# A change to a kernel

A Trainium2 kernel in Tile for eight cores. Each change is traced through the code before it is run; then its result is given, and at the end why.

## The inputs

From the reference program:

~~~python
D_MODEL = 1024
BATCH = 1
SEQ = 1024
DEPTH = 1
CONV_WIDTH = D_MODEL // 2
CONV_KERNEL = 31
N_HEADS = 8
HEAD_DIM = 64
ATT_WIDTH = N_HEADS * HEAD_DIM
N_BRANCH = 2
D_FF = -(-8 * D_MODEL // (3 * 256)) * 256
IN_COLS = 2 * CONV_WIDTH + 3 * ATT_WIDTH + N_BRANCH * D_MODEL
Q_BLOCK = 128
EPS = 1e-6
kernel_name = "hybrid_conformer_stickbreaking_block"
_drawn_inputs = setup_float32
def setup_float32(seed: int = 0) -> dict:
    key = jax.random.key(0)
    ks = jax.random.split(key, 20)
    D = D_MODEL
    return {
        "x": _normal(ks[0], (BATCH, SEQ, D), 1.0),
        "c": _normal(ks[1], (BATCH, D), 1.0),
        "ada_w": _normal(ks[2], (DEPTH, D, 6 * D), D ** -0.5),
        "ada_b": _normal(ks[3], (DEPTH, 6 * D), 0.02),
        "pre_mix_g": 1.0 + _normal(ks[4], (DEPTH, D), 0.02),
        "post_mix_g": 1.0 + _normal(ks[5], (DEPTH, D), 0.02),
        "pre_ffn_g": 1.0 + _normal(ks[6], (DEPTH, D), 0.02),
        "post_ffn_g": 1.0 + _normal(ks[7], (DEPTH, D), 0.02),
        "w_in": _normal(ks[8], (DEPTH, D, IN_COLS), D ** -0.5),
        "conv_w": _normal(ks[9], (DEPTH, CONV_KERNEL, CONV_WIDTH), CONV_KERNEL ** -0.5),
        "conv_b": _normal(ks[10], (DEPTH, CONV_WIDTH), 0.02),
        "conv_ln_g": 1.0 + _normal(ks[11], (DEPTH, CONV_WIDTH), 0.02),
        "conv_ln_b": _normal(ks[12], (DEPTH, CONV_WIDTH), 0.02),
        "w_conv_out": _normal(ks[13], (DEPTH, CONV_WIDTH, D), CONV_WIDTH ** -0.5),
        "w_att_out": _normal(ks[14], (DEPTH, ATT_WIDTH, D), ATT_WIDTH ** -0.5),
        "w_o": _normal(ks[15], (DEPTH, D, D), D ** -0.5),
        "w_ffn_in": _normal(ks[16], (DEPTH, D, 2 * D_FF), D ** -0.5),
        "w_ffn_out": _normal(ks[17], (DEPTH, D_FF, D), D_FF ** -0.5),
    }
def setup_float32(seed=0):
    import zlib
    import numpy as np
    out = dict(_drawn_inputs(seed))
    spreads = {}
    factors = {'pre_mix_g': 4.644,
     'post_mix_g': 4.761,
     'pre_ffn_g': 4.712,
     'post_ffn_g': 23.298,
     'conv_b': 6.61,
     'conv_ln_g': 25.892,
     'conv_ln_b': 26.178}
    for name, (base, spread) in spreads.items():
        noise = np.random.default_rng([zlib.crc32(name.encode()), seed]).standard_normal(out[name].shape)
        drawn = base * np.exp(spread * noise) if base else spread * noise
        out[name] = __import__('jax').numpy.asarray(drawn.astype(out[name].dtype))
    for name, factor in factors.items():
        out[name] = (out[name] * factor).astype(out[name].dtype)
    return out
def setup_inputs():
    return {k: jnp.asarray(v).astype(jnp.bfloat16) for k, v in setup_float32(0).items()}
~~~

## The kernel

This version passes the check below. Lines that stand in the diff are not repeated here, as marked.

~~~python
from contextlib import ExitStack
from concourse import bass, mybir
from concourse.alu_op_type import AluOpType as ALU
from concourse.masks import make_identity
AF = mybir.ActivationFunctionType
BF = mybir.dt.bfloat16
F32 = mybir.dt.float32
I32 = mybir.dt.int32
# ... lines 9 to 16 stand in the diff
    pe, dve, act, pool_e, sp = nc.tensor, nc.vector, nc.scalar, nc.gpsimd, nc.sync
    SYNC = mybir.DependencyInfo(mybir.DependencyClass.Sync, mybir.DependencyReason.DATA)
    sb = es.enter_context(tc.sbuf_pool(name="sb", bufs=1))
    ps = es.enter_context(tc.psum_pool(name="ps", bufs=1))
    def T(name, shape, dt=BF, pool=None, **kw):
# ... lines 22 to 37 stand in the diff
    def bc(dst, src, **kw):
        i = nsem[0]
        nsem[0] += 1
        inc = cc.remote_dma_broadcast_einops(dst, src, remote_sem=cc.sems[i], **kw)
# ... lines 42 to 278 stand in the diff
        p = P([128, 512], tag="sm", bufs=1)
        for d in range(2):
# ... lines 281 to 350 stand in the diff
            a = T(f"aS{m}", [128, 512], pool=lp, tag=f"aS{m}", bufs=1)
# ... lines 352 to 378 stand in the diff
~~~

## The check

Each version is built for the chip and then run in the instruction-level simulator with its race detector on. The run must end, and the outputs must be finite and agree with the reference within bounds. A version can fail by a data race, a semaphore race, a deadlock, NaN or inf, wrong values, a read of memory that it has not written, or a refusal by the build. The simulator fills memory that was never written with NaN and refuses most reads of bytes that still belong to an earlier tile. Tile gives a tile its slot at its first write; tiles of one tag take their slots in the order in which the code first writes them, while other ready work may be reordered; a deadlock over slots is found when the kernel is built.

## Change 1, to the kernel above

~~~diff
--- before.py
+++ after.py
@@ -9,8 +9,9 @@
 GR = [list(range(8))]
 EPS = 1e-6
 NEG = -239616.0
+ALLC = ("core_a", "core_b", "hbm")
 def input_shard_spec():
-    return {}
+    return {"ada_w": (None, ALLC, None), "c": (None, ALLC)}
 def kernel(tc, ins, outs):
     nc = tc.nc
     es = ExitStack()
@@ -22,16 +23,15 @@
         return (pool or sb).tile(shape, dt, name=name, **kw)
     def P(shape, dt=F32, tag="mm", bufs=4, name=None):
         return ps.tile(shape, dt, name=name or tag, tag=tag, bufs=bufs)
-    mod1 = T("mod1", [128, 8, 2], F32)
-    mod2 = T("mod2", [128, 8, 4], F32)
+    mod1 = T("mod1", [128, 8, 16], F32)
+    mod2 = T("mod2", [128, 8, 32], F32)
     hA = [T(f"hA{h}", [128, 8, 8, 64]) for h in range(2)]
     h2A = [T(f"h2A{h}", [128, 8, 8, 64]) for h in range(2)]
     gR = [[T(f"gR{h}{i}", [128, 8, 64]) for i in range(2)] for h in range(2)]
     cR = [T(f"cR{h}", [128, 4, 64]) for h in range(2)]
     oR = [T(f"oR{h}", [128, 4, 64]) for h in range(2)]
     aR = [T(f"aR{h}", [128, 22, 64]) for h in range(2)]
-    FD = [nc.dram_tensor(f"FD{h}", [8, 128, 512], BF) for h in range(2)]
-    dsts = [mod1[:], mod2[:]] + [t[:] for t in hA + h2A + cR + oR + aR] + [t[:] for g in gR for t in g] + [t[:, :, :] for t in FD]
+    dsts = [mod1[:], mod2[:]] + [t[:] for t in hA + h2A + cR + oR + aR] + [t[:] for g in gR for t in g]
     NS = 24
     cc = es.enter_context(tc.collective(replica_groups=GR, shared_outs=dsts, sems=NS))
     nsem = [0]
@@ -42,237 +42,366 @@
         cc.wait_inc(cc.sems[i], inc, acquire=[dst])
     early = tc.sbuf_pool(name="early", bufs=1)
     ep = early.__enter__()
+    es.enter_context(tc.manual_schedule())
+    warm = T("warm", [128, 512])
+    dve.memset(warm[:], 0.0)
+    act.activation(warm[:, 0:1], warm[:, 0:1], AF.Sigmoid)
+    c1 = T("c1", [1, 128])
+    sp.dma_start(out=c1[:], in_=ins["c"][:, :])
+    ada1 = T("ada1", [128, 2048], pool=ep)
+    sp.dma_start(out=ada1[:], in_=ins["ada_w"][0][:, 0:2048])
     pid = sp.partition_id()
-    c8 = T("c8", [8, 128])
-    sp.dma_start(out=c8[:], in_=ins["c"][0].rearrange("(k p) -> k p", p=128))
-    ada1 = T("ada1", [128, 8, 256], pool=ep)
-    sp.dma_start(out=ada1[:], in_=ins["ada_w"][0].rearrange("(k p) c -> p k c", p=128)[:, :, bass.ds(pid * 256, 256)])
-    xh = [T(f"xh{h}", [128, 512]) for h in range(2)]
-    for h in range(2):
-        for d in range(2):
-            sp.dma_start(out=xh[h][64 * d:64 * d + 64, :], in_=ins["x"][0][bass.ds(pid * 64 + h * 512, 64), d * 512:(d + 1) * 512])
+    xh = T("xh", [128, 2, 512])
+    for d in range(2):
+        sp.dma_start(out=xh[64 * d:64 * d + 64], in_=ins["x"][0].rearrange("(h t) c -> t h c", h=2)[bass.ds(pid * 64, 64), :, d * 512:(d + 1) * 512])
     prm = T("prm", [128, 128])
     dve.memset(prm[:], 0.0)
-    sp.dma_start(out=prm[0:48, :], in_=ins["ada_b"][0].rearrange("(k p) -> k p", p=128))
+    act.dma_start(out=prm[0:48, :], in_=ins["ada_b"][0].rearrange("(k p) -> k p", p=128))
     for i, n in enumerate(["pre_mix_g", "post_mix_g", "pre_ffn_g", "post_ffn_g"]):
-        sp.dma_start(out=prm[48 + 8 * i:56 + 8 * i, :], in_=ins[n][0].rearrange("(k p) -> k p", p=128))
+        act.dma_start(out=prm[48 + 8 * i:56 + 8 * i, :], in_=ins[n][0].rearrange("(k p) -> k p", p=128))
     W = ins["w_in"][0].rearrange("(k p) c -> p k c", p=128)
     wi = T("wi", [128, 8, 576], pool=ep)
-    for i, base in ((0, 1024), (1, 1536), (2, 2048), (3, 0), (4, 512)):
-        sp.dma_start(out=wi[:, :, 64 * i:64 * i + 64], in_=W[:, :, bass.ds(pid * 64 + base, 64)])
-    for i, base in enumerate((2560, 3584)):
-        sp.dma_start(out=wi[:, :, 320 + 128 * i:448 + 128 * i], in_=W[:, :, bass.ds(pid * 128 + base, 128)])
-    for i, n in enumerate(["conv_ln_g", "conv_ln_b"]):
-        for f in range(4):
-            sp.dma_start(out=prm[80 + 4 * i + f:81 + 4 * i + f, :].rearrange("o (r p) -> o r p", r=8),
-                         in_=ins[n].rearrange("o (r f p) -> o f r p", f=4, p=16)[:, f])
-    for i in range(2):
-        sp.dma_start(out=prm[88:89, 64 * i:64 * i + 64], in_=ins["conv_b"][0:1, bass.ds(pid * 64, 64)])
-    cw = T("cw", [16, 2, 64])
-    dve.memset(cw[:], 0.0)
-    sp.dma_start(out=cw[0:15], in_=ins["conv_w"][0].rearrange("t c -> t c")[0:30].rearrange("(i two) c -> i two c", two=2)[:, :, bass.ds(pid * 64, 64)])
-    sp.dma_start(out=cw[15:16, 0, :], in_=ins["conv_w"][0][30:31, bass.ds(pid * 64, 64)])
-    ada2 = T("ada2", [128, 8, 512], pool=ep)
+    WSEG = ((1024, 64, 0), (1536, 64, 64), (2048, 64, 128), (0, 64, 192), (512, 64, 256), (2560, 128, 320), (3584, 128, 448))
+    def load_w(i):
+        base, n, o = WSEG[i]
+        return sp.dma_start(out=wi[:, :, o:o + n], in_=W[:, :, bass.ds(pid * n + base, n)])
+    def gate(dma, key):
+        tc.add_manual_dep(dma.ins, marks[key].ins.name, SYNC, reason="pace")
+    marks = {}
     ident = T("ident", [128, 128])
     make_identity(nc, ident[:])
-    identf = T("identf", [64, 64], F32)
-    dve.tensor_copy(identf[:], ident[0:64, 0:64])
+    mask = T("mask", [128, 128])
+    pool_e.memset(mask[:], NEG)
+    pool_e.affine_select(out=mask[:], in_=mask[:], compare_op=ALU.is_ge, fill=0.0, base=0, pattern=[[1, 128]], channel_multiplier=-1)
     id2 = T("id2", [128, 64])
     dve.tensor_tensor(id2[:], ident[:, 0:64], ident[:, 64:128], ALU.add)
     pairM = T("pairM", [128, 2, 64], F32)
     dve.tensor_copy(pairM[:], id2[:].unsqueeze(1).to_broadcast([128, 2, 64]))
-    zer = T("zer", [128, 1024])
-    dve.memset(zer[:], 0.0)
-    mask = T("mask", [128, 128])
-    dve.memset(mask[:], NEG)
-    pool_e.affine_select(out=mask[:], in_=mask[:], compare_op=ALU.is_ge, fill=0.0, base=0, pattern=[[1, 128]], channel_multiplier=-1)
     ones = T("ones", [128, 128])
     dve.memset(ones[:], 1.0)
     onesd = T("onesd", [128, 128])
     dve.memset(onesd[:], 1.0 / 512)
-    def rsqrt_col(ss, p, n):
-        v = T("rv", [128, 1], F32, tag="rv", bufs=4)
-        w = T("rw", [128, 1], F32, tag="rw", bufs=4)
-        y = T("ry", [128, 1], F32, tag="ry", bufs=4)
-        t = T("rt", [128, 1], F32, tag="rt", bufs=4)
-        dve.tensor_scalar(v[:p], ss, 1.0 / n, EPS, ALU.mult, ALU.add)
-        dve.tensor_scalar(w[:p], v[:p], -0.5, 0.0, ALU.mult, ALU.add)
-        dve.tensor_scalar(y[:p].bitcast(I32), v[:p].bitcast(I32), -0.5, 1597463007.0, ALU.mult, ALU.add)
+    identf = T("identf", [64, 64], F32)
+    pool_e.tensor_copy(identf[:], ident[0:64, 0:64])
+    zer = T("zer", [128, 1024])
+    pool_e.memset(zer[:], 0.0)
+    U2 = T("U2", [128, 1056])
+    pool_e.memset(U2[:], 0.0)
+    Rb = [T(f"Rb{i}", [128, 1032]) for i in range(2)]
+    for r in Rb:
+        pool_e.memset(r[:], 1.0)
+    def rsqrt_cols(ss, p, n, m=1):
+        w = T("rw", [128, 2], F32, tag="rw", bufs=4)
+        y = T("ry", [128, 2], F32, tag="ry", bufs=4)
+        t = T("rt", [128, 2], F32, tag="rt", bufs=4)
+        w, y, t = w[:p, 0:m], y[:p, 0:m], t[:p, 0:m]
+        dve.tensor_scalar(w, ss, -0.5 / n, -0.5 * EPS, ALU.mult, ALU.add)
+        dve.tensor_scalar(y.bitcast(I32), w.bitcast(I32), -0.5, 519526879.0, ALU.mult, ALU.add)
         for _ in range(2):
-            dve.scalar_tensor_tensor(t[:p], y[:p], w[:p], y[:p], ALU.mult, ALU.mult)
-            dve.scalar_tensor_tensor(y[:p], t[:p], 1.5, y[:p], ALU.add, ALU.mult)
+            if m == 1:
+                dve.scalar_tensor_tensor(t, y, w, y, ALU.mult, ALU.mult)
+            else:
+                dve.tensor_tensor(t, y, y, ALU.mult)
+                dve.tensor_tensor(t, t, w, ALU.mult)
+            dve.scalar_tensor_tensor(y, t, 1.5, y, ALU.add, ALU.mult)
         return y
-    junk = [T(f"junk{i}", [128, 512]) for i in range(2)]
-    jn = [0]
-    def row_rstd(src, n=1024):
-        ss = T("ss", [128, 1], F32, tag="ss", bufs=4)
-        jn[0] ^= 1
-        act.activation(junk[jn[0]][:], src, AF.Square, accum_out=ss[:])
+    junk = T("junk", [128, 512])
+    def sq_sum(src, ss):
+        act.activation(junk[:], src, AF.Square, accum_out=ss)
+    def pair_rstd(ss, m=1):
         sm = P([128, 8], tag="sm", bufs=1)
-        pe.matmul(sm[:, 0:1], lhsT=pairM[:].rearrange("p a b -> p (a b)"), rhs=ss[:], start=True, stop=True)
-        return rsqrt_col(sm[:, 0:1], 128, n)
-    def to_T(xs, A, B, dst):
+        pe.matmul(sm[:, 0:m], lhsT=pairM[:].rearrange("p a b -> p (a b)"), rhs=ss, start=True, stop=True)
+        return rsqrt_cols(sm[:, 0:m], 128, 1024, m)
+    def to_T(xs):
         tr = P([128, 4, 2, 64], BF, tag="tr", bufs=1)
         for kk in range(4):
             pe.transpose(tr[:, kk].rearrange("p d t -> p (d t)"), xs[:, kk * 128:(kk + 1) * 128], ident[:])
-        tmp = T("tTmp", [128, 2, 4, 64], F32, tag="tTmp", bufs=1)
-        dve.tensor_tensor(tmp[:], tr[:].rearrange("p k d t -> p d k t"),
+        return tr
+    def affine_T(tr, A, B, dst):
+        tmp = T("tTmp", [128, 2, 4, 64], tag="tTmp", bufs=1)
+        dve.tensor_tensor(tmp[:], tr.rearrange("p k d t -> p d k t"),
                           A.rearrange("p (d k) -> p d k", d=2).unsqueeze(3).to_broadcast([128, 2, 4, 64]), ALU.mult)
-        dve.tensor_tensor(dst.rearrange("p (d k) t -> p d k t", d=2), tmp[:],
-                          B.rearrange("p (d k) -> p d k", d=2).unsqueeze(3).to_broadcast([128, 2, 4, 64]), ALU.add)
-    cps = P([128, 8], BF, tag="sm", bufs=1)
-    pe.transpose(cps[:], c8[:], ident[0:8, 0:8])
-    csg = T("csg", [128, 8], F32)
-    act.activation(csg[:], cps[:], AF.Sigmoid)
-    cT = T("cT", [128, 8])
-    dve.tensor_tensor(cT[:], cps[:], csg[:], ALU.mult)
+        return dve.tensor_tensor(dst.rearrange("p (d k) t -> p d k t", d=2), tmp[:],
+                                 B.rearrange("p (d k) -> p d k", d=2).unsqueeze(3).to_broadcast([128, 2, 4, 64]), ALU.add)
+    cps = P([128, 2], BF, tag="sm", bufs=1)
+    pe.transpose(cps[:, 0:1], c1[:], ident[0:1, 0:1])
+    csg = T("csg", [128, 1], F32)
+    act.activation(csg[:], cps[:, 0:1], AF.Sigmoid)
+    cT = T("cT", [128, 1])
+    dve.tensor_tensor(cT[:], cps[:, 0:1], csg[:], ALU.mult)
     def modvec(ada, nch, dst, nm):
-        mp = P([128, 8], tag="sm", bufs=1)
+        mp = P([128, 32], tag="sm", bufs=1)
         for j in range(nch):
-            for k in range(8):
-                pe.matmul(mp[:, j:j + 1], lhsT=ada[:, k, j * 128:(j + 1) * 128], rhs=cT[:, k:k + 1], start=k == 0, stop=k == 7)
+            pe.matmul(mp[:, j:j + 1], lhsT=ada[:, j * 128:(j + 1) * 128], rhs=cT[:], start=True, stop=True)
         m = T(nm, [128, nch], F32)
-        dve.tensor_copy(m[:], mp[:, 0:nch])
+        marks[nm] = dve.tensor_copy(m[:], mp[:, 0:nch])
         bc(dst[:], m[:], repeat="R p f -> S p R f")
-    modvec(ada1, 2, mod1, "mo1")
-    xs1 = []
+    def modsum(src, o, n):
+        dve.tensor_reduce(md[:, o:o + n], src[:].rearrange("p r m -> p m r"), mybir.AxisListType.X, ALU.add)
+        dve.tensor_tensor(md[:, o:o + n], md[:, o:o + n], pT[:, o:o + n], ALU.add)
+    modvec(ada1, 16, mod1, "mo1")
+    load_w(0)
+    load_w(1)
+    pps = P([128, 128], BF, tag="ys", bufs=1)
+    pe.transpose(pps[:], prm[:], ident[:])
+    pT = T("pT", [128, 96], F32)
+    dve.tensor_copy(pT[:], pps[:, 0:96])
+    ssx = T("ssx", [128, 2], F32)
     for h in range(2):
-        rs = row_rstd(xh[h][:])
+        sq_sum(xh[:, h, :], ssx[:, h:h + 1])
+    rs = pair_rstd(ssx[:], 2)
+    trx = []
+    for h in range(2):
         xs = T(f"xs1{h}", [128, 512], pool=ep)
-        dve.tensor_scalar(xs[:], xh[h][:], rs[:], 0.0, ALU.mult, ALU.add)
-        xs1.append(xs)
-    pps = P([128, 128], BF, tag="sm", bufs=1)
-    pe.transpose(pps[:], prm[:], ident[:])
-    pT = T("pT", [128, 128], F32)
-    dve.tensor_copy(pT[:], pps[:])
+        dve.tensor_scalar(xs[:], xh[:, h, :], rs[:, h:h + 1], 0.0, ALU.mult, ALU.add)
+        tr = to_T(xs)
+        t = T(f"xT{h}", [128, 4, 2, 64], pool=ep)
+        act.activation(t[:], tr[:], AF.Copy)
+        trx.append(t)
+    for i in (2, 3, 4):
+        gate(load_w(i), "mo1")
     md = T("md", [128, 48], F32)
-    dve.tensor_tensor(md[:, 0:16], mod1[:].rearrange("p r j -> p (r j)"), pT[:, 0:16], ALU.add)
+    modsum(mod1, 0, 16)
     A1 = T("A1", [128, 8], F32)
     dve.scalar_tensor_tensor(A1[:], md[:, 8:16], 1.0, pT[:, 48:56], ALU.add, ALU.mult)
     for h in range(2):
         ht = T(f"hT{h}", [128, 8, 64])
-        to_T(xs1[h][:], A1[:], md[:, 0:8], ht[:])
+        marks["hT", h] = affine_T(trx[h][:], A1[:], md[:, 0:8], ht[:])
         bc(hA[h][:], ht[:], repeat="R p k t -> S p R k t")
-    cwp = P([128, 16], BF, tag="sm", bufs=1)
-    pe.transpose(cwp[:], cw[:].rearrange("i a c -> i (a c)"), ident[0:16, 0:16])
-    cwT = T("cwT", [128, 16])
+    for i in (5, 6):
+        gate(load_w(i), ("hT", 1))
+    pr2 = T("pr2", [16, 128])
+    dve.memset(pr2[:], 0.0)
+    for i, n in enumerate(["conv_ln_g", "conv_ln_b"]):
+        for f in range(4):
+            act.dma_start(out=pr2[4 * i + f:4 * i + f + 1, :].rearrange("o (r p) -> o r p", r=8),
+                          in_=ins[n].rearrange("o (r f p) -> o f r p", f=4, p=16)[:, f])
+    for i in range(2):
+        sp.dma_start(out=pr2[8:9, 64 * i:64 * i + 64], in_=ins["conv_b"][0:1, bass.ds(pid * 64, 64)])
+    cw = T("cw", [16, 2, 64])
+    dve.memset(cw[:], 0.0)
+    sp.dma_start(out=cw[0:15], in_=ins["conv_w"][0][0:30].rearrange("(i two) c -> i two c", two=2)[:, :, bass.ds(pid * 64, 64)])
+    sp.dma_start(out=cw[15:16, 0, :], in_=ins["conv_w"][0][30:31, bass.ds(pid * 64, 64)])
+    wps = P([128, 512], bufs=2)
+    for i in range(9):
+        w_ = pe.matmul(wps[:], lhsT=warm[:, 0:128], rhs=warm[:], start=True, stop=True)
+        if i == 0:
+            gate(w_, ("hT", 0))
+    cwp = P([128, 32], BF, tag="sm", bufs=1)
+    pe.transpose(cwp[:, 0:16], cw[:].rearrange("i a c -> i (a c)"), ident[0:16, 0:16])
+    pe.transpose(cwp[:, 16:32], pr2[:], ident[0:16, 0:16])
+    cwT = T("cwT", [128, 32])
     dve.tensor_copy(cwT[:], cwp[:])
+    cpar = T("cpar", [128, 16], F32)
+    dve.tensor_copy(cpar[:], cwp[:, 16:32])
     Dg = T("Dg", [128, 16, 64])
-    dve.tensor_tensor(Dg[:], id2[:].unsqueeze(1).to_broadcast([128, 16, 64]), cwT[:].unsqueeze(2).to_broadcast([128, 16, 64]), ALU.mult)
+    dve.tensor_tensor(Dg[:], id2[:].unsqueeze(1).to_broadcast([128, 16, 64]), cwT[:, 0:16].unsqueeze(2).to_broadcast([128, 16, 64]), ALU.mult)
+    AD = ins["ada_w"][0]
+    ada2 = T("ada2", [128, 4096], pool=ep)
+    wco = T("wco", [128, 4, 1024])
+    wao = T("wao", [128, 4, 1024])
+    wo = T("wo", [128, 8, 1024])
+    wf = T("wf", [128, 8, 704])
+    wfoA = T("wfoA", [128, 11, 1024])
+    wfo = [wfoA[:, F, :] for F in range(11)]
+    FI = ins["w_ffn_in"][0].rearrange("(k p) c -> p k c", p=128)
+    FO = ins["w_ffn_out"][0].rearrange("(r f p) c -> f r p c", f=22, p=16)
+    WO = ins["w_o"][0].rearrange("(k p) c -> p k c", p=128)
+    loads = []
+    def ld(dst, src):
+        loads.append(lambda: sp.dma_start(out=dst, in_=src))
+    for i in range(4):
+        ld(ada2[:, 1024 * i:1024 * i + 1024], AD[:, 2048 + 1024 * i:3072 + 1024 * i])
+    for t, n in ((wco, "w_conv_out"), (wao, "w_att_out")):
+        src = ins[n][0].rearrange("(r f p) c -> f r p c", f=4, p=16)
+        for f in range(4):
+            ld(t[:, f, :], src[f])
+    for k in range(8):
+        ld(wo[:, k, :], WO[:, k, :])
+    for k in range(4):
+        for i in range(2):
+            ld(wf[:, 2 * k:2 * k + 2, 352 * i:352 * i + 352], FI[:, 2 * k:2 * k + 2, bass.ds(pid * 352 + 2816 * i, 352)])
+    for F in range(11):
+        ld(wfo[F], FO[F])
+    def pace(inst, n=1):
+        for _ in range(n):
+            if loads:
+                d = loads.pop(0)()
+                tc.add_manual_dep(d.ins, inst.ins.name, SYNC, reason="pace")
     qT = T("qT", [64, 1024])
     kT = T("kT", [64, 1024])
     vt = T("vt", [128, 8, 64])
-    U2 = T("U2", [128, 1056])
-    dve.memset(U2[:], 0.0)
-    marks = {}
-    def mmK(out, h, c0, c1):
+    def mm8(out, w, c0, c1, src, n=1):
         for k in range(8):
-            i = pe.matmul(out, lhsT=wi[:, k, c0:c1], rhs=hA[h][:, :, k, :], start=k == 0, stop=k == 7)
+            i = pe.matmul(out, lhsT=w[:, k, c0:c1], rhs=src[:, :, k, :], start=k == 0, stop=k == 7)
+            if k % 4 == 3:
+                pace(i, n)
+            if k == 3:
+                yield
         return i
-    def proj_qk(h):
-        p = P([128, 512])
-        marks["qk", h] = mmK(p[:], h, 0, 128)
+    def proj_qk(h, n=1):
+        p = P([128, 512], bufs=2)
+        yield from mm8(p[:], wi, 0, 128, hA[h], n)
         act.activation(qT[:, h * 512:(h + 1) * 512], p[0:64, :], AF.Copy)
-        dve.tensor_copy(kT[:, h * 512:(h + 1) * 512], p[64:128, :])
-    def proj_v(h):
-        p = P([128, 4, 64])
+        act.activation(kT[:, h * 512:(h + 1) * 512], p[64:128, :], AF.Copy)
+        yield
+    def proj_v(h, n=1):
+        p = P([128, 4, 64], bufs=2)
         for b in range(4):
             for k in range(8):
                 for g in range(2):
                     i = pe.matmul(p[64 * g:64 * g + 64, b, :], lhsT=hA[h][:, 2 * b + g, k, :], rhs=wi[:, k, 128:192], start=k == 0, stop=k == 7)
-        marks["v", h] = i
+        pace(i, n)
         dve.tensor_copy(vt[:, 4 * h:4 * h + 4, :], p[:])
-    def proj_u(h):
-        p = P([128, 512])
-        marks["u", h] = mmK(p[:], h, 192, 320)
+    def proj_u(h, n=1):
+        p = P([128, 512], bufs=2)
+        yield from mm8(p[:], wi, 192, 320, hA[h], n)
         sg = T("usg", [64, 512], tag="usg", bufs=1)
         act.activation(sg[:], p[64:128, :], AF.Sigmoid)
         o = 30 + h * 512
         dve.tensor_tensor(U2[0:64, o:o + 512], p[0:64, :], sg[:], ALU.mult)
         dve.tensor_copy(U2[64:128, o - 1:o + 511], U2[0:64, o:o + 512])
-    def proj_g(h, i):
-        p = P([128, 512])
-        marks["g%d" % i, h] = mmK(p[:], h, 320 + 128 * i, 448 + 128 * i)
+        yield
+    def proj_g(h, i, n=1):
+        p = P([128, 512], bufs=2)
+        yield from mm8(p[:], wi, 320 + 128 * i, 448 + 128 * i, hA[h], n)
         gs = T(f"gS{h}{i}", [128, 512], pool=ep)
         act.activation(gs[:], p[:], AF.Sigmoid)
         bc(gR[h][i][:], gs[:], rearrange="R p (S t) -> S p R t", sizes=dict(t=64))
+        yield
     def conv(h):
-        p = P([128, 256], tag="ys", bufs=1)
+        p = P([128, 256], bufs=2)
         for i in range(16):
             for g in range(2):
                 c0 = h * 512 + g * 256 + 2 * i
-                pe.matmul(p[64 * g:64 * g + 64, :], lhsT=Dg[:, i, :], rhs=U2[:, c0:c0 + 256], start=i == 0, stop=i == 15)
+                m = pe.matmul(p[64 * g:64 * g + 64, :], lhsT=Dg[:, i, :], rhs=U2[:, c0:c0 + 256], start=i == 0, stop=i == 15)
+        pace(m, 2)
         cs = T("cS", [64, 512], tag="cS", bufs=2)
         for g in range(2):
-            dve.tensor_scalar(cs[:, g * 256:(g + 1) * 256], p[64 * g:64 * g + 64, :], pT[64 * g:64 * g + 64, 88:89], 0.0, ALU.add, ALU.add)
+            act.activation(cs[:, g * 256:(g + 1) * 256], p[64 * g:64 * g + 64, :], AF.Identity, bias=cpar[64 * g:64 * g + 64, 8:9])
         bc(cR[h][:], cs[:], rearrange="R (f p) (S t) -> S (R p) f t", sizes=dict(p=16, t=64))
-    Rb = [T(f"Rb{i}", [128, 1032]) for i in range(2)]
-    for r in Rb:
-        dve.memset(r[:], 1.0)
-    def attention(h):
-        o = P([64, 512], tag="o2", bufs=1)
-        for b in range(4 * h, 4 * h + 4):
-            L = (b + 1) * 128
-            nb = T("nb", [128, 1024], F32, tag="nb", bufs=2)
-            be = T("be", [128, 1024], tag="be", bufs=2)
-            for s0 in range(0, L, 512):
-                w = min(512, L - s0)
-                z = P([128, 512])
-                last = s0 + w == L
-                pe.matmul(z[:, 0:w], lhsT=qT[:, b * 128:(b + 1) * 128], rhs=kT[:, s0:s0 + w], start=True, stop=not last)
-                if last:
-                    pe.matmul(z[:, w - 128:w], lhsT=ident[:], rhs=mask[:], start=False, stop=True)
-                act.activation(nb[:, s0:s0 + w], z[:, 0:w], AF.Sigmoid, scale=-0.125)
-                act.activation(be[:, s0:s0 + w], z[:, 0:w], AF.Sigmoid, scale=0.125)
-            r = Rb[b % 2]
-            dve.tensor_tensor_scan(r[:, 2:L + 1][:, ::-1], nb[:, 1:L][:, ::-1], zer[:, 1:L], 1.0, ALU.mult, ALU.add)
-            dve.tensor_tensor(be[:, 0:L], be[:, 0:L], r[:, 2:L + 2], ALU.mult)
-            tr = P([128, 1024], BF, tag="tr", bufs=1)
-            for j in range(b + 1):
-                pe.transpose(tr[:, j * 128:(j + 1) * 128], be[:, j * 128:(j + 1) * 128], ident[:])
-            aT = T("aT", [128, 1024], tag="aT", bufs=2)
-            act.activation(aT[:, 0:L], tr[:, 0:L], AF.Copy)
-            for j in range(b + 1):
-                pe.matmul(o[:, (b % 4) * 128:(b % 4 + 1) * 128], lhsT=vt[:, j, :], rhs=aT[:, j * 128:(j + 1) * 128], start=j == 0, stop=j == b)
-        os_ = T("oS", [64, 512], tag="oS", bufs=2)
-        dve.tensor_copy(os_[:], o[:])
-        bc(oR[h][:], os_[:], rearrange="R (f p) (S t) -> S (R p) f t", sizes=dict(p=16, t=64))
-    def gate(dma, key):
-        tc.add_manual_dep(dma.ins, marks[key].ins.name, SYNC, reason="pace")
-    proj_qk(0)
-    proj_v(0)
-    attention(0)
-    proj_u(0)
-    conv(0)
-    proj_g(0, 0)
-    proj_g(0, 1)
-    proj_qk(1)
-    proj_v(1)
-    proj_u(1)
-    conv(1)
-    proj_g(1, 0)
-    proj_g(1, 1)
-    AD = ins["ada_w"][0].rearrange("(k p) c -> p k c", p=128)
-    gate(sp.dma_start(out=ada2[:], in_=AD[:, :, bass.ds(pid * 512 + 2048, 512)]), ("qk", 0))
-    wco = T("wco", [128, 4, 1024])
-    wao = T("wao", [128, 4, 1024])
-    for t, n, key in ((wco, "w_conv_out", ("u", 0)), (wao, "w_att_out", ("g0", 0))):
-        src = ins[n][0].rearrange("(r f p) c -> f r p c", f=4, p=16)
+    nbt, bet, aTt, ot = {}, {}, {}, {}
+    def att_z(b):
+        L = (b + 1) * 128
+        nb = T("nb", [128, 1024], F32, tag="nb", bufs=2)
+        be = T("be", [128, 1024], tag="be", bufs=2)
+        for s0 in range(0, L, 512):
+            w = min(512, L - s0)
+            z = P([128, 512], tag="z", bufs=2)
+            last = s0 + w == L
+            pe.matmul(z[:, 0:w], lhsT=qT[:, b * 128:(b + 1) * 128], rhs=kT[:, s0:s0 + w], start=True, stop=not last)
+            if last:
+                pe.matmul(z[:, w - 128:w], lhsT=ident[:], rhs=mask[:], start=False, stop=True)
+            act.activation(nb[:, s0:s0 + w], z[:, 0:w], AF.Sigmoid, scale=-0.125)
+            act.activation(be[:, s0:s0 + w], z[:, 0:w], AF.Sigmoid, scale=0.125)
+        r = Rb[b % 2]
+        dve.tensor_tensor_scan(r[:, 2:L + 1][:, ::-1], nb[:, 1:L][:, ::-1], zer[:, 1:L], 1.0, ALU.mult, ALU.add)
+        dve.tensor_tensor(be[:, 0:L], be[:, 0:L], r[:, 2:L + 2], ALU.mult)
+        bet[b] = be
+    def att_tr(b):
+        L = (b + 1) * 128
+        tr = P([128, 1024], BF, tag="tr", bufs=1)
+        for j in range(b + 1):
+            pe.transpose(tr[:, j * 128:(j + 1) * 128], bet[b][:, j * 128:(j + 1) * 128], ident[:])
+        aTt[b] = T("aT", [128, 1024], tag="aT", bufs=2)
+        act.activation(aTt[b][:, 0:L], tr[:, 0:L], AF.Copy)
+    def att_av(b):
+        h = b // 4
+        if b % 4 == 0:
+            ot[h] = P([64, 512], tag="o", bufs=1)
+        for j in range(b + 1):
+            pe.matmul(ot[h][:, (b % 4) * 128:(b % 4 + 1) * 128], lhsT=vt[:, j, :], rhs=aTt[b][:, j * 128:(j + 1) * 128], start=j == 0, stop=j == b)
+        if b % 4 == 3:
+            os_ = T("oS", [64, 512], tag="oS", bufs=2)
+            act.activation(os_[:], ot[h][:], AF.Copy)
+            bc(oR[h][:], os_[:], rearrange="R (f p) (S t) -> S (R p) f t", sizes=dict(p=16, t=64))
+    x2 = [T(f"x2{h}", [128, 512], F32) for h in range(2)]
+    ggb = []
+    def ln(h, res):
+        u = cR[h]
+        sm = P([128, 64], tag="sm", bufs=1)
         for f in range(4):
-            gate(sp.dma_start(out=t[:, f, :], in_=src[f]), key)
-    wo = T("wo", [128, 8, 1024])
-    for k in range(4):
-        gate(sp.dma_start(out=wo[:, 2 * k:2 * k + 2, :], in_=ins["w_o"][0].rearrange("(k p) c -> p k c", p=128)[:, 2 * k:2 * k + 2]),
-             ("g1", 0) if k < 2 else ("qk", 1))
-    wf = T("wf", [128, 8, 704])
-    FI = ins["w_ffn_in"][0].rearrange("(k p) c -> p k c", p=128)
-    for i in range(2):
-        gate(sp.dma_start(out=wf[:, :, 352 * i:352 * i + 352], in_=FI[:, :, bass.ds(pid * 352 + 2816 * i, 352)]), ("u", 1))
-    modvec(ada2, 4, mod2, "mo2")
-    dve.tensor_tensor(md[:, 16:48], mod2[:].rearrange("p r j -> p (r j)"), pT[:, 16:48], ALU.add)
+            pe.matmul(sm[:], lhsT=onesd[:], rhs=u[:, f, :], start=f == 0, stop=f == 3)
+        xc = T("xc", [128, 4, 64], F32, tag="xc", bufs=2)
+        dve.tensor_tensor(xc[:], u[:], sm[:].unsqueeze(1).to_broadcast([128, 4, 64]), ALU.subtract)
+        sq = T("sq", [128, 4, 64], tag="sq", bufs=1)
+        act.activation(sq[:], xc[:], AF.Square)
+        yield
+        sm = P([64, 1], tag="sm", bufs=1)
+        for f in range(4):
+            pe.matmul(sm[:], lhsT=sq[:, f, :], rhs=ones[:, 0:1], start=f == 0, stop=f == 3)
+        rs = rsqrt_cols(sm[:], 64, 512)
+        yield
+        sm = P([128, 64], tag="sm", bufs=1)
+        pe.matmul(sm[:], lhsT=rs.to_broadcast([64, 128]), rhs=identf[:], start=True, stop=True)
+        dve.tensor_tensor(xc[:], xc[:], sm[:].unsqueeze(1).to_broadcast([128, 4, 64]), ALU.mult)
+        yl = T("yl", [128, 4, 64], tag="yl", bufs=1)
+        for f in range(4):
+            dve.tensor_scalar(yl[:, f, :], xc[:, f, :], cpar[:, f:f + 1], cpar[:, 4 + f:5 + f], ALU.mult, ALU.add)
+        sg = T("ysg", [128, 4, 64], tag="ysg", bufs=1)
+        act.activation(sg[:], yl[:], AF.Sigmoid)
+        uc = T("uc", [128, 4, 64], tag="uc", bufs=2)
+        dve.tensor_tensor(uc[:], yl[:], sg[:], ALU.mult)
+        res.append(uc)
+        yield
+    def branch(h, i, wt, r, res):
+        p = P([128, 8, 64], tag="ys", bufs=1)
+        for m in range(8):
+            for f in range(4):
+                j = pe.matmul(p[:, m, :], lhsT=wt[:, f, m * 128:(m + 1) * 128], rhs=r[:, f, :], start=f == 0, stop=f == 3)
+            if m == 3:
+                yield
+        pace(j)
+        m_ = T(f"mg{i}", [128, 8, 64], tag=f"mg{i}", bufs=2)
+        dve.tensor_tensor(m_[:], p[:], gR[h][i][:], ALU.mult)
+        res.append(m_)
+        yield
+    def ystage(h, mm):
+        mg = T("mg", [128, 8, 64], tag="mg", bufs=1)
+        dve.tensor_tensor(mg[:], mm[0][:], mm[1][:], ALU.add)
+        yo = P([128, 512], tag="ys", bufs=1)
+        for k in range(8):
+            for d in range(2):
+                j = pe.matmul(yo[64 * d:64 * d + 64, :], lhsT=mg[:, k, :], rhs=wo[:, k, d * 512:(d + 1) * 512], start=k == 0, stop=k == 7)
+        pace(j)
+        ss = T("ss", [128, 1], F32, tag="ss", bufs=4)
+        sq_sum(yo[:], ss[:])
+        yield
+        rs = pair_rstd(ss[:])
+        dve.scalar_tensor_tensor(x2[h][:], yo[:], rs, ggb[0][:], ALU.mult, ALU.mult)
+        dve.tensor_tensor(x2[h][:], x2[h][:], xh[:, h, :], ALU.add)
+        ss = T("ss", [128, 1], F32, tag="ss", bufs=4)
+        sq_sum(x2[h][:], ss[:])
+        yield
+        rs = pair_rstd(ss[:])
+        xs = T("xs2", [128, 512], tag="xs2", bufs=1)
+        dve.tensor_scalar(xs[:], x2[h][:], rs, 0.0, ALU.mult, ALU.add)
+        yield
+        tr = to_T(xs)
+        ht = T(f"h2T{h}", [128, 8, 64])
+        affine_T(tr[:], A2[:], md[:, 24:32], ht[:])
+        bc(h2A[h][:], ht[:], repeat="R p k t -> S p R k t")
+        yield
+    def go(*gs):
+        for g in gs:
+            if callable(g):
+                g()
+            elif isinstance(g, tuple):
+                g[0](*g[1:])
+            else:
+                next(g, None)
+    qk0, u0, ga0, gb0 = proj_qk(0, 1), proj_u(0, 2), proj_g(0, 0, 2), proj_g(0, 1, 2)
+    qk1, u1, ga1, gb1 = proj_qk(1, 1), proj_u(1), proj_g(1, 0), proj_g(1, 1)
+    ucs, mgs = [[], []], [[], []]
+    L0, L1 = ln(0, ucs[0]), ln(1, ucs[1])
+    go(qk0, qk0, (proj_v, 0), (att_z, 0), (att_z, 1), u0, u0, (att_z, 2), (att_tr, 0), (att_tr, 1))
+    go(ga0, (att_z, 3), ga0, (att_av, 0), (att_av, 1), (conv, 0), (att_tr, 2), gb0, (att_tr, 3), gb0, (att_av, 2))
+    modvec(ada2, 32, mod2, "mo2")
+    go((att_av, 3))
+    go(qk1, qk1, L0, (proj_v, 1), (att_z, 4), L0, u1, L0, u1)
+    modsum(mod2, 16, 32)
     A2 = T("A2", [128, 8], F32)
     dve.scalar_tensor_tensor(A2[:], md[:, 32:40], 1.0, pT[:, 64:72], ALU.add, ALU.mult)
-    ggb = []
     for i, (m0, g0) in enumerate(((16, 56), (40, 72))):
         g = T(f"gg{i}", [128, 8])
         dve.tensor_tensor(g[:], md[:, m0:m0 + 8], pT[:, g0:g0 + 8], ALU.mult)
@@ -281,70 +410,29 @@
             for kk in range(4):
                 pe.matmul(p[64 * d:64 * d + 64, kk * 128:(kk + 1) * 128], lhsT=g[:, 4 * d + kk:4 * d + kk + 1].to_broadcast([128, 64]), rhs=ident[:], start=True, stop=True)
         gb = T(f"ggb{i}", [128, 512])
-        dve.tensor_copy(gb[:], p[:])
+        act.activation(gb[:], p[:], AF.Copy)
         ggb.append(gb)
+    yc0 = branch(0, 0, wco, ucs[0][0], mgs[0])
+    ya0 = branch(0, 1, wao, oR[0], mgs[0])
+    go(yc0, (att_z, 5), yc0, (att_tr, 4), ya0, ya0, (att_av, 4))
+    Y0 = ystage(0, mgs[0])
+    go((conv, 1), (att_z, 6), Y0, (att_tr, 5), ga1, Y0, (att_av, 5), ga1, L1, Y0, (att_z, 7), (att_tr, 6), gb1, L1, Y0, (att_av, 6), gb1, L1)
+    yc1 = branch(1, 0, wco, ucs[1][0], mgs[1])
+    go(yc1, yc1, (att_tr, 7))
     early.__exit__(None, None, None)
     lp = es.enter_context(tc.sbuf_pool(name="late", bufs=1, reuse_waits="tile"))
-    wfoA = T("wfoA", [128, 11, 1024])
     wfoB = T("wfoB", [128, 11, 1024], pool=lp)
-    wfo = [(wfoA if F < 11 else wfoB)[:, F if F < 11 else F - 11, :] for F in range(22)]
-    FO = ins["w_ffn_out"][0].rearrange("(r f p) c -> f r p c", f=22, p=16)
-    for F in range(11):
-        gate(sp.dma_start(out=wfo[F], in_=FO[F]), ("g1", 1))
-    x2 = [T(f"x2{h}", [128, 512], F32) for h in range(2)]
-    def ystage(h):
-        u = cR[h]
-        sm = P([128, 3, 64], tag="ys", bufs=1)
-        for f in range(4):
-            pe.matmul(sm[:, 0, :], lhsT=onesd[:], rhs=u[:, f, :], start=f == 0, stop=f == 3)
-        xc = T("xc", [128, 4, 64], F32, tag="xc", bufs=1)
-        dve.tensor_tensor(xc[:], u[:], sm[:, 0, :].unsqueeze(1).to_broadcast([128, 4, 64]), ALU.subtract)
-        sq = T("sq", [128, 4, 64], tag="sq", bufs=1)
-        act.activation(sq[:], xc[:], AF.Square)
-        for f in range(4):
-            pe.matmul(sm[0:64, 1, 0:1], lhsT=sq[:, f, :], rhs=ones[:, 0:1], start=f == 0, stop=f == 3)
-        rs = rsqrt_col(sm[0:64, 1, 0:1], 64, 512)
-        pe.matmul(sm[:, 2, :], lhsT=rs[0:64, :].to_broadcast([64, 128]), rhs=identf[:], start=True, stop=True)
-        dve.tensor_tensor(xc[:], xc[:], sm[:, 2, :].unsqueeze(1).to_broadcast([128, 4, 64]), ALU.mult)
-        yl = T("yl", [128, 4, 64], F32, tag="yl", bufs=1)
-        for f in range(4):
-            dve.tensor_scalar(yl[:, f, :], xc[:, f, :], pT[:, 80 + f:81 + f], pT[:, 84 + f:85 + f], ALU.mult, ALU.add)
-        sg = T("ysg", [128, 4, 64], F32, tag="ysg", bufs=1)
-        act.activation(sg[:], yl[:], AF.Sigmoid)
-        uc = T("uc", [128, 4, 64], tag="uc", bufs=1)
-        dve.tensor_tensor(uc[:], yl[:], sg[:], ALU.mult)
-        mm = []
-        for i, (wt, r) in enumerate(((wco, uc), (wao, oR[h]))):
-            p = P([128, 8, 64])
-            for m in range(8):
-                for f in range(4):
-                    pe.matmul(p[:, m, :], lhsT=wt[:, f, m * 128:(m + 1) * 128], rhs=r[:, f, :], start=f == 0, stop=f == 3)
-            m_ = T(f"mg{i}", [128, 8, 64], tag=f"mg{i}", bufs=1)
-            dve.tensor_tensor(m_[:], p[:], gR[h][i][:], ALU.mult)
-            mm.append(m_)
-        mg = T("mg", [128, 8, 64], tag="mg", bufs=1)
-        dve.tensor_tensor(mg[:], mm[0][:], mm[1][:], ALU.add)
-        yo = P([128, 512], tag="ys", bufs=1)
-        for k in range(8):
-            for d in range(2):
-                marks["y", h] = pe.matmul(yo[64 * d:64 * d + 64, :], lhsT=mg[:, k, :], rhs=wo[:, k, d * 512:(d + 1) * 512], start=k == 0, stop=k == 7)
-        rs = row_rstd(yo[:])
-        dve.scalar_tensor_tensor(x2[h][:], yo[:], rs[:], ggb[0][:], ALU.mult, ALU.mult)
-        dve.tensor_tensor(x2[h][:], x2[h][:], xh[h][:], ALU.add)
-        rs = row_rstd(x2[h][:])
-        xs = T("xs2", [128, 512], tag="xs2", bufs=1)
-        dve.tensor_scalar(xs[:], x2[h][:], rs[:], 0.0, ALU.mult, ALU.add)
-        ht = T(f"h2T{h}", [128, 8, 64])
-        to_T(xs[:], A2[:], md[:, 24:32], ht[:])
-        bc(h2A[h][:], ht[:], repeat="R p k t -> S p R k t")
+    for F in range(11, 22):
+        wfo.append(wfoB[:, F - 11, :])
+        ld(wfo[F], FO[F])
+    go((att_av, 7))
     def ffn_in(h):
         for m, M in enumerate((128, 128, 96)):
-            pg = P([128, 512])
-            for k in range(8):
-                pe.matmul(pg[0:M, :], lhsT=wf[:, k, m * 128:m * 128 + M], rhs=h2A[h][:, :, k, :], start=k == 0, stop=k == 7)
-            pu = P([128, 512])
-            for k in range(8):
-                marks["f%d" % m, h] = pe.matmul(pu[0:M, :], lhsT=wf[:, k, 352 + m * 128:352 + m * 128 + M], rhs=h2A[h][:, :, k, :], start=k == 0, stop=k == 7)
+            pg = P([128, 512], bufs=2)
+            yield from mm8(pg[0:M, :], wf, m * 128, m * 128 + M, h2A[h])
+            yield
+            pu = P([128, 512], tag="z", bufs=2)
+            yield from mm8(pu[0:M, :], wf, 352 + m * 128, 352 + m * 128 + M, h2A[h])
             sg = T("fsg", [128, 512], tag="fsg", bufs=2)
             act.activation(sg[0:M], pg[0:M, :], AF.Sigmoid)
             dve.tensor_tensor(sg[0:M], pg[0:M, :], sg[0:M], ALU.mult)
@@ -352,27 +440,33 @@
             dve.tensor_tensor(a[0:M], pu[0:M, :], sg[0:M], ALU.mult)
             nf = M // 16
             bc(aR[h][:, 8 * m:8 * m + nf, :], a[0:M], rearrange="R (f p) (S t) -> S (R p) f t", sizes=dict(p=16, t=64))
+            yield
     def ffn_out(h):
-        y = P([128, 512])
+        y = P([128, 512], tag="o", bufs=1)
         for F in range(22):
             for d in range(2):
                 pe.matmul(y[64 * d:64 * d + 64, :], lhsT=aR[h][:, F, :], rhs=wfo[F][:, d * 512:(d + 1) * 512], start=F == 0, stop=F == 21)
-        rs = row_rstd(y[:])
+            if F in (7, 15):
+                yield
+        ss = T("ss", [128, 1], F32, tag="ss", bufs=4)
+        sq_sum(y[:], ss[:])
+        yield
+        rs = pair_rstd(ss[:])
         t = T("fo", [128, 512], F32, tag="fo", bufs=1)
-        dve.scalar_tensor_tensor(t[:], y[:], rs[:], ggb[1][:], ALU.mult, ALU.mult)
+        dve.scalar_tensor_tensor(t[:], y[:], rs, ggb[1][:], ALU.mult, ALU.mult)
         fs = T("fs", [128, 512], tag="fs", bufs=2)
         dve.tensor_tensor(fs[:], t[:], x2[h][:], ALU.add)
-        bc(FD[h][:, :, :], fs[:], repeat="R p f -> S R p f")
-        dst = outs[0][0].rearrange("(h r j) (d c) -> h d r j c", h=2, r=8, d=2)
+        F_ = hA[h][:].rearrange("p r k t -> p r (k t)")
+        bc(F_, fs[:], repeat="R p f -> S p R f")
+        dst = outs[0][0].rearrange("(h r j) (d c) -> h d j r c", h=2, r=8, d=2)
         for d in range(2):
-            sp.dma_start(out=dst[h, d], in_=FD[h][:, 64 * d:64 * d + 64, :])
-    ystage(0)
-    attention(1)
-    for F in range(11, 22):
-        gate(sp.dma_start(out=wfo[F], in_=FO[F]), ("y", 0))
-    ffn_in(0)
-    ystage(1)
-    ffn_out(0)
-    ffn_in(1)
-    ffn_out(1)
+            sp.dma_start(out=dst[h, d], in_=F_[64 * d:64 * d + 64])
+        yield
+    ya1 = branch(1, 1, wao, oR[1], mgs[1])
+    f0, f1 = ffn_in(0), ffn_in(1)
+    go(f0, f0, ya1, ya1, f0, f0)
+    Y1 = ystage(1, mgs[1])
+    go(Y1, f0, f0, Y1, f0, f0, Y1, f0, f0, Y1, f0, f0)
+    o0, o1 = ffn_out(0), ffn_out(1)
+    go(o0, o0, o0, f1, o0, *[f1] * 11, o1, o1, o1, o1)
     es.close()
~~~

### Trace

1. Hunks in order.
 - Header: `input_shard_spec` shards `ada_w` rows and `c` over the eight cores.
 - Tiles: `mod1` becomes [128,8,16] and `mod2` [128,8,32]. The DRAM tensors `FD` go, and `hA` becomes the last broadcast's landing place.
 - Setup: `tc.manual_schedule()`, new `c1`, `ada1` [128,2048], `ada2` [128,4096], a `w_in` load in seven segments, and `rsqrt_cols` with a new constant.
 - Loads: a `loads` list, `ld`, and `pace`, which issues one queued DMA per call.
 - Compute: `proj_qk`, `proj_u`, `proj_g`, `ln`, `branch`, `ystage`, `ffn_in` and `ffn_out` become generators driven by `go`. PSUM tags are mm(2), z(2), tr, o, ys, sm.
 - Late part: `wfoB` in the late pool, its loads appended to `loads`, and a final order of f0, Y1, o0, f1, o1.

2. Partial modulation. With 1024/8 = 128 rows per core, `ada1` is [128,2048] and `c1` is [1,128]. `modvec` does one matmul per column j, 16 and then 32. `mod1` receives eight partials, and `tensor_reduce` over "p r m -> p m r" sums them in F32. The sum does not depend on core order, and `md[:, 0:16]` plus `md[:, 16:48]` covers 48 chunks. Each matmul has `start=True`. The Trainium skill's PSUM page says that this clears bits and not data over the bank, and nothing accumulates here, so earlier columns survive. How the harness reads the axis names is not printed.

3. Transpose of `c1`: does a single 2-byte output column damage a neighbour? The PSUM page says that a 2-byte transpose writes in pairs and fills the missing partner with zero. `cps = P([128, 2], BF, ...)` leaves room for it and only column 0 is read. Closed by that shape.

4. Constant in `rsqrt_cols`. Now w = -v/2. As int32, its bits equal vb - 2^23 - 2^31. Times -0.5 this is 1073741824 + 4194304 - vb/2. Adding 519526879 gives 1597463007 - vb/2, the old seed. The Newton step uses w as before. Right.

5. PSUM slots: mm 2 + z 2 + tr 1 + o 1 + ys 1 + sm 1 = 8 banks, and the largest tiles are 2 KiB. Could a generator hold a bufs=1 bank across a yield while another wants it? `branch` yields after m == 3 holding ys; between the two `yc0` calls only `att_z` runs, on z. `ystage` holds ys to its second step; between come `att_tr` (tr) and `ga1` (mm). `ln` reads each sm before its yield. `ffn_out` holds o after `att_av(7)` has finished with it. No cycle appears.

6. Generator step counts. `proj_qk`, `proj_u` and `proj_g` take two steps each, and get two. `ln` has three and gets three. `ystage` has four; Y0 and Y1 each get four. `ffn_in` has 4 x 3 = 12: f0 gets 2 + 2 + 8, f1 gets 1 + 11. `ffn_out` has four; o0 gets three and then one, o1 four. All run to the end.

7. `hA[h]` reused for the final rows: can a peer's write land while this core still reads `hA`? A peer sends `fs` after its `x2[h]`, which needed this core's `gR`, `oR` and `cR` broadcasts. Those come from the projections that read `hA[h]`, including the last, `gb1`. So the reads precede the arrival through data and semaphores. Broadcasts: 2 mod + 2 hA + 4 gR + 2 cR + 2 oR + 2 h2A + 6 aR + 2 final = 22, below `NS = 24`.

8. Weight queue. DMAs exist only when `d = loads.pop(0)()` runs, so each weight must be popped before its reader is written. Queue positions: `ada2` 1-4, `wco` 5-8, `wao` 9-12, `wo` 13-20, `wf` 21-28 (k in range(4), two halves), `wfo[0..10]` 29-39. After the late pool opens, `wfo[11..21]` are 40-50.

9. Pops by hand. `mm8` paces at k = 3 and k = 7, n each.
 - qk0 (n=1): 2. proj_v(0): 3. u0 (n=2): 7. ga0: 11. conv(0), `pace(m, 2)`: 13. gb0: 17.
 - `modvec(ada2, ...)` reads positions 1-4: issued.
 - qk1: 19. proj_v(1): 20. u1: 22. yc0: 23, reading 5-8. ya0: 24, reading 9-12.
 - conv(1): 26. Y0: 27, reading `wo` 13-20. ga1: 29. gb1: 31. yc1: 32.

10. At 32 pops the late pool opens and 11 loads are appended, so 18 remain. f0's first two steps pop 2: 34. ya1: 35. Two more f0 steps: 37. Y1's first step: 38. The remaining eight f0 steps pop 8: 46. `wf`, at 21-28, was issued before f0 began. Is 46 enough for `ffn_out`?

11. `go(o0, o0, o0, f1, o0, ...)`: the first o0 step runs F = 0..7, the second 8..15, the third 16..21 and then `sq_sum`. `ffn_out` itself contains no `pace`. Position 46 is `wfo[17]`, because 40 is `wfo[11]`. So `wfo[18]` to `wfo[21]`, that is `wfoB[:, 7:11, :]`, have no DMA yet. The third o0 step issues `rhs=wfo[F][:, d * 512:(d + 1) * 512]` for F = 18..21. Their loads at positions 47-50 are created only by f1's first four paces, written later.

12. Could something order the loads first? Dependencies come from the order in which the code writes accesses, so the later DMA becomes a write after the read, never its producer. Each of these DMAs also gets a manual dependency on an f1 matmul that follows o0's matmuls on the PE, and the Trainium skill's TensorE page says that matmuls start and complete in program order. The scheduling mode cannot move it ahead. No flush of `loads` stands in the printed lines, and the gaps around `ffn_in` are single context stretches printed by the diff.

13. What the bytes hold. `wfoB` is 11 x 1024 x 2 = 22528 bytes per partition; slices 7..10 cover its last 8192 bytes. The early pool held `ada1` 4096, `wi` 9216, `ada2` 8192, xs1 2048, xT 2048, gS 4096 = 29696 bytes, and the late pool is opened after its exit with `reuse_waits="tile"`. So those bytes may be an earlier tile's, or unwritten; either way the tile's own data is absent. The simulator refuses the first kind of read.

14. Remaining places. o1 runs after f1, where all 50 loads have been popped, so only o0 is affected. Manual dependencies through `marks` (`"mo1"`, `("hT",0)`, `("hT",1)`) all name earlier instructions, so they close no cycle.

15. Weighing. The PSUM tags, seed constant, `hA` reuse and generator counts close. The queue count does not: 46 pops against the 50 that `ffn_out(0)` needs, on every core and every schedule. The forecast is a read of `wfoB` slices that have not been loaded, met at the first matmul with F = 18. NaN in the output would only follow if that read were let through.

Verdict before the run: it reads memory that it has not written, or goes out of bounds (chance of passing: 4 in 100).

### Result

The version was refused by the build.

~~~text
ValueError: Not enough space for pool "early" with 29 kb per partition, max_allocated=0 in MemoryType.SB. There was 25.75 kb per partition left
Pool allocated at kernel.py:59
~~~

## Trying a fix

Pool "early" needs 29 kb per partition and 25.75 are left. Its 29 are `ada1` 4, `wi` 9, `ada2` 8, `xs1` 2, `xT` 2 and `gS` 4. The change widened `ada2` by not sharding its columns, while `sb` takes about 182. At least 3.25 must go. `fsg` (2 kb) and `fo` (2 kb) are first written after `late` opens, yet `sb` reserves them throughout. In `lp` they share early's bytes; the `late` pool grows only from 25 to 29.

Two ordering slips follow. Steps 10 and 11: 46 pops, but `ffn_out(0)` needs 50; `n=2` on the `pu` product supplies them. `(att_z, 2)` needs a third `be` while both of its two slots await `att_tr`, likely a slot deadlock; `(att_tr, 0)` moves before it.

~~~diff
--- before.py
+++ after.py
@@ -395,5 +395,5 @@
     ucs, mgs = [[], []], [[], []]
     L0, L1 = ln(0, ucs[0]), ln(1, ucs[1])
-    go(qk0, qk0, (proj_v, 0), (att_z, 0), (att_z, 1), u0, u0, (att_z, 2), (att_tr, 0), (att_tr, 1))
+    go(qk0, qk0, (proj_v, 0), (att_z, 0), (att_z, 1), u0, u0, (att_tr, 0), (att_z, 2), (att_tr, 1))
     go(ga0, (att_z, 3), ga0, (att_av, 0), (att_av, 1), (conv, 0), (att_tr, 2), gb0, (att_tr, 3), gb0, (att_av, 2))
     modvec(ada2, 32, mod2, "mo2")
@@ -433,6 +433,6 @@
             yield
             pu = P([128, 512], tag="z", bufs=2)
-            yield from mm8(pu[0:M, :], wf, 352 + m * 128, 352 + m * 128 + M, h2A[h])
-            sg = T("fsg", [128, 512], tag="fsg", bufs=2)
+            yield from mm8(pu[0:M, :], wf, 352 + m * 128, 352 + m * 128 + M, h2A[h], 2)
+            sg = T("fsg", [128, 512], pool=lp, tag="fsg", bufs=2)
             act.activation(sg[0:M], pg[0:M, :], AF.Sigmoid)
             dve.tensor_tensor(sg[0:M], pg[0:M, :], sg[0:M], ALU.mult)
@@ -453,5 +453,5 @@
         yield
         rs = pair_rstd(ss[:])
-        t = T("fo", [128, 512], F32, tag="fo", bufs=1)
+        t = T("fo", [128, 512], F32, pool=lp, tag="fo", bufs=1)
         dve.scalar_tensor_tensor(t[:], y[:], rs, ggb[1][:], ALU.mult, ALU.mult)
         fs = T("fs", [128, 512], tag="fs", bufs=2)
~~~

Moving 4 kb out of `sb` leaves 29.75 kb, against 29 for `early` and 29 for `late`, so both fit with 0.75 to spare. By the end of f0 the demand is 52 pops, enough for all 50 loads. At most two `be` tiles are live. The main risk is a further fault hidden behind the space refusal, such as the sharding names or the reuse of `hA` as the final landing place. Chance of passing: 72 in 100.

The patched version passed the check.

The build now accepts both pools and the whole check passes; it was not run on a chip. The patch cures the refusal. Pacing and reorder were not tested alone. "The change widened `ada2`" is false: 8192 bytes before and after. "Likely a slot deadlock" is unproven: the transposes of `be` 0 do not wait for `be` 2, so `(att_tr, 0)` first may be needless order. f1 paces no load now. `fs` could move too.

## Why change 1 failed

The deciding rule is the build's: a scoped pool must fit in what the long-lived pool leaves. The Trainium skill's SBUF page gives the limit, about 208 KiB, or 212992 bytes per partition. The printed `sb` tiles, rounded up to 32 bytes, sum to 186464, which leaves 26528; 160 bytes stay unaccounted for.

Before the change `sb` took 183328 and `early` 27648, together 210976, so 2016 bytes were spare by this count. `ada1` and `ada2` keep their sizes. The change adds 2048 to `early`, the `xT` tiles, and a net 3136 to `sb`: chiefly `mg0` and `mg1` at `bufs=2`, `warm`, the second `xc` and the larger `mod1` and `mod2`, less savings such as `junk` and `tTmp`.

The unloaded `wfoB` slices are a second fault by the code, which no run showed: a DMA written after a read cannot produce its data. The kernel before wrote the `wfo` loads ahead of `ffn_out(0)`.

On a chip. The build refuses this version, so no program exists and nothing reaches a chip.

The trace in hindsight. No step added up SBUF. Step 13 reached 29696 for `early` and used it only to ask whose bytes `wfoB` holds; that the pool fits beside `sb` was assumed. Every `sb` shape is printed, and 186464 + 29696 = 216160 exceeds 212992. Step 1 listed the larger tiles without `xT`, `warm` or the doubled `mg` buffers. It also says that `pace` issues one queued DMA per call; a call issues up to `n`, as step 9 counts.

Steps 8 to 12 recount correctly, but the build stopped before any read, so no run showed that fault. In the patched version f0 adds six pops, which gives 52 for 50 loads. Step 15 ranked the read first although a build refusal comes before it.

To carry over. When a change adds tiles or raises `bufs` in a kernel already near 208 KiB per partition, add the long-lived pool to the scoped pool opened beside it before tracing any run-time fault.
